# A change to a kernel

A Trainium2 kernel in raw Bass. Each change is traced through the code before it is run; then its result is given, and at the end why.

## The inputs

From the reference program:

~~~python
D_MODEL = 2048
BATCH = 1
SEQ = 256
DEPTH = 2
N_EVEN = (DEPTH + 1) // 2
N_ODD = DEPTH // 2
N_MEM = 256
ROPE_THETA = 500000.0
ROT_FRAC = 4
EPS = 1e-6
Q_BLOCK = 128
MLA_HEADS = 8
MLA_Q_RANK = 512
MLA_KV_RANK = 256
MLA_NOPE = 128
MLA_ROPE = 64
MLA_V = 128
MOBA_HEADS = 8
MOBA_DH = 128
MOBA_BLOCK = 256
MOBA_TOPK = 3
MOBA_QCHUNK = 32
SWA_HEADS = 16
SWA_KV_HEADS = 2
SWA_DH = 64
SWA_WINDOW = 128
DIL_HEADS = 6
DIL_DH = 128
DIL_PATTERNS = ((128, 1), (512, 4), (2048, 16))
MEM_HEADS = 4
MEM_DH = 128
MEMQ_W = MEM_HEADS * MEM_DH
EVEN_VW = MLA_HEADS * MLA_V + MOBA_HEADS * MOBA_DH + MEMQ_W
EVEN_SPLITS = (MLA_Q_RANK, MLA_KV_RANK, MLA_ROPE, 3 * MOBA_HEADS * MOBA_DH, MEMQ_W, EVEN_VW)
EVEN_IN = sum(EVEN_SPLITS)
ODD_VW = SWA_HEADS * SWA_DH + DIL_HEADS * DIL_DH + MEMQ_W
ODD_SPLITS = ((SWA_HEADS + 2 * SWA_KV_HEADS) * SWA_DH, 3 * DIL_HEADS * DIL_DH, MEMQ_W, ODD_VW)
ODD_IN = sum(ODD_SPLITS)
GRID_W = 64
CTX_LEN = 256
N_MIXERS = 2
N_LRU = (DEPTH + 1) // 2
def setup_inputs(seed=0):
    out = dict(first_inputs(seed))
    for name, value in second_inputs(seed + 1).items():
        if name != "x":
            out[name + "_2"] = value
    return out
def setup_inputs(seed=0):
    import zlib
    import numpy as np
    out = dict(_drawn_inputs(seed))
    spreads = {}
    factors = {'ev_norm_g': 8.0,
     'ev_q_norm_g': 8.0,
     'ev_kv_norm_g': 8.0,
     'ev_mem_norm_g': 8.0,
     'od_norm_g': 8.0,
     'od_sinks': 33.362,
     'od_mem_norm_g': 8.0,
     'final_norm_g': 2.807,
     'lru_conv_b_2': 3.117,
     'lru_gate_b_2': 25.695,
     'att_q_norm_2': 8.0,
     'att_k_norm_2': 8.0,
     'att_lambda_2': 6.981,
     'att_subln_2': 4.822}
    for name, (base, spread) in spreads.items():
        noise = np.random.default_rng([zlib.crc32(name.encode()), seed]).standard_normal(out[name].shape)
        drawn = base * np.exp(spread * noise) if base else spread * noise
        out[name] = __import__('jax').numpy.asarray(drawn.astype(out[name].dtype))
    for name, factor in factors.items():
        out[name] = (out[name] * factor).astype(out[name].dtype)
    return out
~~~

## The kernel

This version passes the check below. Parts that the changes do not touch are left out, as marked.

~~~python
import math
from contextlib import ExitStack
import numpy as np
import concourse.bass as bass
from concourse import mybir
F32 = mybir.dt.float32
F32R = mybir.dt.float32r
ACT = mybir.ActivationFunctionType
ALU = mybir.AluOpType
AX = mybir.AxisListType.X
P = 128
SEQ = 256
D = 2048
KT = D // P
TT = SEQ // P
EPS = 1e-6
NEG = -1e30
MLA_HEADS, MLA_QR, MLA_KVR, NOPE, ROPE, MLA_DV = 8, 512, 256, 128, 64, 128
# ... lines 19 to 22 left out
EV_CKV = MLA_QR
EV_KPE = EV_CKV + MLA_KVR
EV_LAT = EV_KPE + ROPE
EV_QKV = 0
EV_QM = EV_QKV + 3 * MOBA_HEADS * DH
EV_GATE = EV_QM + MEMW
EV_W = EV_GATE + EV_VW
# ... lines 30 to 38 left out
OD_GATE = OD_QM + MEMW
OD_VW = SWA_HEADS * SWA_DH + DIL_HEADS * DH + MEMW
OD_IN = OD_GATE + OD_VW
EV_QA = EV_QKV
EV_KVA = EV_QA + MLA_HEADS * (NOPE + ROPE)
# ... lines 44 to 47 left out
CHUNK = 512
SLOTS = 8
HIS = 4
UNIT = 2 * CHUNK
# ... lines 52 to 126 left out
MOBA = Heads("moba", "plain", EV_QKV, EV_QKV + 1024, EV_QKV + 2048, EV_GATE + EV_Y_B * P, EV_Y_B, "causal", SC128)
MLA = Heads("mla", "mla", EV_QA, EV_KVA, EV_KVA + NOPE, EV_GATE, 0, "causal", (NOPE + ROPE) ** -0.5)
SWA = [Heads(f"swa{j}", "swa", 512 * j, j, OD_VC + 64 * j, OD_GATE + 512 * j, 4 * j, "swa", SC64, sink=8 * j) for j in range(2)]
# ... lines 130 to 137 stand in the diff
        self.even = heads in (MEM_EV, MOBA, MLA)
MOD_UNITS = iter(range(8 * N_MOD))
def with_mod(units, pairs):
# ... lines 141 to 144 left out
    for k in range(n + 1):
        for _ in range(places.count(k)):
            out += [("mod", next(MOD_UNITS)), ("mod", next(MOD_UNITS))]
        out += units[k:k + 1]
    return out
def lay_turns(first, plan, units):
    turns, at = [], 0
    for j, (heads, i, counts, pairs) in enumerate(plan):
        gaps = []
# ... lines 154 to 177 left out
OD_TURNS = lay_turns(10, [(SWA[j], i, (1, 3, 2, 1), (0, 1, 1, 1)) for j in range(2) for i in range(4)]
# ... lines 179 to 182 left out
RING = []
# ... lines 184 to 214 left out
POS = {unit: at for at, unit in enumerate(RING)}
assert len(POS) == len(RING)
UNIT0 = {stage: POS[stage, 0] for stage in ("od_out", "lru_in", "lru_out", "att_in", "att_out")}
LO_BY = []
# ... lines 219 to 230 left out
SPLIT_UNITS = [U for U, by in enumerate(LO_BY) if by is not None]
# ... lines 232 to 246 left out
    return max(POS[stage, u] for u in range(c * units_of(stage), (c + 1) * units_of(stage))) + 1
# ... lines 248 to 251 left out
EVICTED = ([(stage, c) for stage in ("mkv0", "mkv1", "ev_a") for c in range(2)] + [("ev_b", c) for c in EV_PRE + EV_FILL]
           + [("uq", c) for c in range(3)] + [("ukv", c) for c in range(4)] + [("ev_b", 8)] + [("od_b", c) for c in OD_PRE + (8,) + OD_FILL] + [("od_c", 0)])
BANKS = {}
_turned = 0
for _g, _chunk in enumerate(EVICTED):
    if _g < 6:
        BANKS[_chunk] = (2 * (_g % 2), 2 * (_g % 2) + 1)
    elif _chunk == ("od_b", OD_PRE[0]):
        BANKS[_chunk] = (2, 7)
        _turned = 0
    else:
# ... lines 263 to 272 stand in the diff
    g = EVICTED.index((stage, c))
    held = [2 * e + w + 1 for e in range(g) for w in range(2) if BANKS[EVICTED[e]][w] == BANKS[stage, c][m]]
    return max(held) if held else 0
def rows_free(bank, before):
    return max(2 * e + w + 1 for e in range(EVICTED.index(before)) for w in range(2) if BANKS[EVICTED[e]][w] == bank)
# ... lines 278 to 286 left out
def value_chunk(turn):
# ... lines 288 to 290 left out
    if h is MLA:
        return "ukv", i
    return ("ev_b", 4 + i // 2) if h is MOBA else ("od_b", 6 if h is DIL else 2)
ROPES = ("kpe", "moba0", "moba1", "mla", "swa0", "swa1", "dil")
def roped(name):
    return ROPES.index(name) + 1
YT = [("ev", p, 4 + j % 4) for j, p in enumerate((8, 9))] + [("ev", p, 2 + p % 2) for p in (4, 5, 6, 7)] + [("ev", p, 6 + p % 2) for p in range(4)] \
# ... lines 298 to 304 stand in the diff
CTX_BEHIND = {27: (4,), 29: (5,), 31: (6,), 32: (7,), 33: (2,), 34: (0,), 35: (1, 3)}
def build(nc, t, consts, out):
    ctx = ExitStack()
    with ctx:
        def sb(name, shape, dtype=F32, owner=ctx):
            return owner.enter_context(nc.sbuf_tensor(name, shape, dtype))
        def sem(name):
            return ctx.enter_context(nc.semaphore(name))
        PS = ctx.enter_context(nc.psum_tensor("ps", [P, 8, CHUNK], F32))
        X = sb("x_res", [P, TT, D])
# ... lines 315 to 321 stand in the diff
        HS = sb("head_stats", [P, 2, 16])
        SC = sb("scalars", [P, 512])
        with ExitStack() as as_landed:
            RA = sb("ring", [P, SLOTS, UNIT], owner=as_landed)
        WL = sb("ring_lo", [P, SLOTS, UNIT], F32R)
        WH = sb("ring_hi", [P, HIS, UNIT], F32R)
        with ExitStack() as first:
            MKVB = sb("mem_kv", [P, 2 * TT * 2 * MEMW], owner=first)
            with ExitStack() as start:
                MEMB = sb("mem_rows", [P, TT * D], owner=start)
# ... lines 332 to 334 left out
            HB = sb("proj", [P, 12800], owner=first)
# ... lines 336 to 342 left out
        def raw(U, n=UNIT):
            return RA[:, U % SLOTS, 0:n]
        def high(U, n=UNIT):
            return WH[:, SPLIT_BEFORE[U] % HIS, 0:n]
        def low(U, n=UNIT):
# ... lines 348 to 363 left out
        ident = const("ident")
        SUBG, QG, KG, SINK = BC[:, 0:128], BC[:, 128:192], BC[:, 192:256], BC[:, 256:272]
        MKV = MKVB[:].rearrange("p (l t c) -> p l t c", l=2, t=TT)
        HE = HB[:, 0:TT * EV_W].rearrange("p (t c) -> p t c", c=EV_W)
        HO = HB[:, 0:TT * OD_IN].rearrange("p (t c) -> p t c", c=OD_IN)
        MEMX = MEMB[:].rearrange("p (t d) -> p t d", t=TT)
        GR = GRB[:].rearrange("p (v c) -> p v c", c=P)
        HQ = AR[:, 0:TT * EV_LAT].rearrange("p (t c) -> p t c", c=EV_LAT)
# ... lines 372 to 383 left out
        MODS_EV, MODS_OD = HB[:, TT * EV_W:TT * EV_W + CHUNK], a_qrt
# ... lines 385 to 395 left out
        LA = LAF.rearrange("p (d s) -> p d s", d=2)
        LW = LWF.rearrange("p (d s) -> p d s", d=2)
        LTAB = SC[:, 164:164 + 18 * 12].rearrange("p (k j) -> p k j", j=12)
# ... lines 399 to 404 stand in the diff
        G_LAT, G_CTX, G_ATT = BUF[:, 12288:14336], BUF[:, 14336:16384], BUF[:, 0:D]
        TMP_G = G_LAT.rearrange("p (j c) -> p j c", j=4)
        ONES = BUF[:, 17408:17536]
# ... lines 408 to 419 left out
        GACC = d_y[:, 3 * 1024:3 * 1024 + CHUNK]
        DSQ = BUF[:, 13312:16384]
        DT1, DT2 = d_qkt[:, 0:512], d_qkt[:, 512:1024]
        DS48, DS8 = SC[:, 0:48], SC[:, 48:56]
        DYH, DYL = FTH[:, :, 0:SEQ], FTL[:, :, 0:SEQ]
        s_mem = [sem(f"mem_landed{q}") for q in range(4)]
        s_first_rows = sem("first_vector_rows_loaded")
        s_const, s_consta, s_rows, s_x, s_bc, s_ctx, s_fg, s_cx2, s_out = map(sem, (
            "const_loaded", "first_const_loaded", "vector_rows_loaded", "x_loaded", "bcast_loaded",
# ... lines 429 to 435 stand in the diff
        s_rope, s_kpe, s_kpt = map(sem, ("rope_done", "kpe_transposed", "kpe_ready"))
        s_kd, s_kdt, s_kts, s_t1, s_qk, s_sc, s_sm, s_mx, s_ex, s_pt, s_pe, s_o, s_rl, s_ys, s_yt, s_yh, s_ye = map(sem, (
            "swa_keys_doubled", "swa_keys_transposed", "swa_keys_ready", "head_qk_transposed", "head_qk_ready", "head_scores",
            "head_masked", "head_max", "head_exp", "head_p_transposed", "head_p_ready", "head_out", "head_recip", "head_y",
            "y_pair_transposed", "y_pair_hi", "y_pair_lo"))
        s_sk, s_sk2, s_l2 = map(sem, ("sink_shifted", "sink_max", "sink_added"))
        s_mods, s_modt, s_modd, s_msc = map(sem, ("mod_rows_ready", "mod_summed", "mod_ready", "mod_scale_ready"))
        s_gm, s_gsum = map(sem, ("gate_mod_step", "gate_summed"))
        s_dve = sem("vector_step")
        s_lam, s_exl, s_ltab, s_xg, s_xn0, s_xn1 = map(sem, (
            "lru_decay_ready", "lru_exp_ready", "lru_table_ready", "x_times_final_g", "rows0_chunk_normalized", "rows1_chunk_normalized"))
        SQUARED = np.cumsum([2, 2, 4, 2, 2]).tolist()
        s_gw = [sem(f"gate_weights_landed{b}") for b in range(2)]
        s_ri = sem("last_gates_taken")
        s_cv, s_xc, s_gt, s_sg, s_gs, s_ab, s_w2a, s_w2, s_sqr, s_ix, s_b, s_sn, s_hsum, s_y, s_bv = map(sem, (
            "lru_conv_tap", "lru_conv", "lru_gates", "lru_sigmoids", "lru_silu", "lru_a", "lru_a2", "lru_1ma2", "lru_sqrt",
            "lru_ix", "lru_b", "lru_scan", "lru_sum", "lru_y", "lru_block_vectors"))
        s_yhi, s_ylo = map(sem, ("y_hi", "y_lo"))
        s_dg, s_gb, s_gbe = map(sem, ("gate_diag", "gate_bcast", "gate_bcast_ready"))
        s_dqe, s_dstep, s_tstep, s_pstep, s_dm, s_dp0, s_qn = map(sem, (
            "diff_chunk_evicted", "diff_head_step", "diff_tail_step", "diff_prep_step", "diff_qk_ms", "diff_qk_root", "diff_qk_normal"))
        s_e1, s_e2, s_e3, s_e4, s_e5, s_e8, s_e9, s_e10, s_e11, s_oe = map(sem, (
            "diff_qk_transposed", "diff_qk_ready", "diff_scores", "diff_max", "diff_exp", "diff_weights",
            "diff_w_transposed", "diff_w_ready", "diff_o", "diff_o_ready"))
        s_om, s_or, s_oy, s_dyt, s_dye = map(sem, ("diff_o_ms", "diff_o_root", "diff_y", "diff_y_transposed", "diff_y_ready"))
        s_osq = sem("diff_o_square")
# ... lines 462 to 469 left out
        def landed(U, i=None, per=0):
            return at(16 * (U // SLOTS + 1), i, 16 * per // SLOTS)
        def lo_made(U, i=None, per=0, turns=0):
# ... lines 473 to 475 left out
        def raw_free(U, i=None, per=0, turns=0):
            return s_wused, at(U + 1 - turns * per, i, per)
        @block.sync
        def _(sp):
            sp.dma_start(CST[:], consts[:, 0:NCONST_ALL]).then_inc(s_const, 16)
            def unit(U, w, k0, nk, col, n, i=None, per=0):
                dst = raw(U, nk * n).rearrange("p (k n) -> p k n", k=nk)
                cols = col if i is None else sp.snap(col)
# ... lines 484 to 494 left out
            def weights(U, stage, u):
                c, j = divmod(u, units_of(stage))
                if stage == "mod":
                    layer, chunk = MOD_CHUNK[c]
# ... lines 499 to 508 left out
            for U, (stage, u) in enumerate(RING[:FIRST_LOOPED]):
# ... lines 510 to 523 left out
                if U == 9:
                    sp.dma_start(SUBG, t["att_subln_2"][0].unsqueeze(0).to_broadcast([P, 128])).then_inc(s_bc, 16)
                    sp.dma_start(QG, t["att_q_norm_2"][0].unsqueeze(0).to_broadcast([P, 64])).then_inc(s_bc, 16)
                    sp.dma_start(KG, t["att_k_norm_2"][0].unsqueeze(0).to_broadcast([P, 64])).then_inc(s_bc, 16)
                    sp.dma_start(LV, t["att_lambda_2"][0].rearrange("a b -> (a b)").unsqueeze(0).to_broadcast([P, 256])).then_inc(s_bc, 16)
                    sp.dma_start(SINK, t["od_sinks"][0].unsqueeze(0).to_broadcast([P, 16])).then_inc(s_bc, 16)
# ... lines 530 to 574 left out
            for c in range(4):
                cols = slice(c * CHUNK, (c + 1) * CHUNK)
                if c < 3:
                    sp.wait_ge(s_re, RES0["att_out"] + c + 1)
                    sp.dma_start(ov[:, :, cols], X[:, :, cols]).then_inc(s_out, 16)
                else:
                    for tt in range(TT):
                        sp.wait_ge(s_re, RES0["att_out"] + 4 + tt)
                        sp.dma_start(ov[:, tt, cols], X[:, tt, cols]).then_inc(s_out, 16)
            sp.wait_ge(s_out, 80)
        @block.tensor
        def _(pe):
            def split_ready(U, i=None, per=0):
                pe.wait_ge(*lo_made(U, i, per))
            def multiply(U, k0, nk, kt, n, tiles, x, i=None, per=0, hold=None, order=None, tile_done=None):
# ... lines 590 to 595 left out
                for m, bank in tiles:
                    if hold is not None and m in hold:
                        pe.wait_ge(*hold[m])
# ... lines 599 to 604 left out
                mm.then_inc(s_wused, used_by(U))
# ... lines 606 to 609 left out
            def xt(k, m):
                cols = slice(k * SEQ + m * P, k * SEQ + (m + 1) * P)
                return ATH[:, cols], ATL[:, cols]
            def project(stage, u, x=xt):
                c, j = divmod(u, units_of(stage))
                hold = {m: (s_ge, bank_free(stage, c, m)) for m in range(TT) if bank_free(stage, c, m)} if j == 0 else None
# ... lines 616 to 622 left out
            def out_of_even(u):
                c, j = divmod(u, 10)
                banks = ((0, 1), (4, 5), (2, 6), (0, 1))[c]
                hold = {8: {m: (s_ge, evicted("ev_b", 8)) for m in range(TT)}, 20: {m: (s_ye, 10) for m in range(TT)},
                        30: {m: (s_re, RES0["ev_out"] + 1) for m in range(TT)}}.get(u)
                pe.wait_ge(s_ye, YT_AT["ev", j] + 1)
# ... lines 629 to 631 left out
            def to_features(rows, first=0, count=8, before=None):
                for j in range(first, first + count):
# ... lines 634 to 638 left out
                    for k in range(2):
                        for tt in range(TT):
                            col = (k * TT + tt) * P
                            mm = pe.transpose(PS[:, 4 + q % 4, col:col + P], rows(tt, 2 * j + k), ident)
                    mm.then_inc(s_xt, 1)
                    fills[0] += 1
            def tiles_of(rows):
                return lambda tt, k: rows[:, tt, k * P:(k + 1) * P]
            def features_ready(ahead=0):
                pe.wait_ge(s_xl, fills[0] - ahead)
# ... lines 649 to 670 stand in the diff
                bank = YT[j][2]
                H, gate = (HE, EV_GATE) if layer == "ev" else (HO, OD_GATE)
                before = [e for e in range(j) if YT[e][2] == bank]
                if before:
                    pe.wait_ge(s_ye, before[-1] + 1)
                for k in range(2):
                    for tt in range(TT):
                        c = gate + (2 * p + k) * P
                        mm = pe.transpose(PS[:, bank, (k * TT + tt) * P:(k * TT + tt + 1) * P], H[:, tt, c:c + P], ident)
# ... lines 680 to 690 left out
            def head_turn(turn):
                h, i, n0 = turn.heads, turn.i, 2 * turn.number
                H = HE if turn.even else HO
# ... lines 694 to 700 left out
                if h is MLA:
                    pe.wait_ge(s_ge, evicted("ukv", i))
                for a in range(1 if h.pair else 2):
# ... lines 704 to 706 left out
                    if not h.pair:
                        for tt in range(TT):
                            k = h.k + (2 * i + a) * kv_width
                            rows = H[:, tt, k:k + P] if h.mem is None else MKV[:, h.mem, tt, k:k + P]
# ... lines 711 to 753 left out
                for a in range(2):
                    pe.wait_ge(s_pe, n0 + a + 1)
                    v = h.v if h.pair else h.v + (2 * i + a) * kv_width
                    for tt in range(TT):
                        kts = [kt for kt, t_ in h.blocks if t_ == tt]
                        for kt in kts:
                            rows = H[:, kt, v:v + w] if h.mem is None else MKV[:, h.mem, kt, v:v + w]
                            mm = pe.matmul(PS[:, 6 + a, tt * P:tt * P + w], PT[:, a, h.p_at(kt, tt):h.p_at(kt, tt) + P], rows,
                                           start=(kt == 0), stop=(kt == kts[-1]))
                    mm.then_inc(s_o, 1)
                if turn is OD_TURNS[-1]:
                    y_transposes_of("od", 1)
                    y_transposes_of("od", 2)
# ... lines 767 to 773 stand in the diff
            pe.wait_ge(s_first_rows, 16 * len(VECTORS[0]))
            pe.transpose(PS[:, 2, 0:VEC_ROWS[0]], GR[0:VEC_ROWS[0], 0, :], ident[0:VEC_ROWS[0], 0:VEC_ROWS[0]]).then_inc(s_vt, 1)
            def mem0(k, m):
                return xt(k, m)
            def mem1(k, m):
                cols = slice(k * SEQ + m * P, k * SEQ + (m + 1) * P)
                return M1H[:, cols], M1L[:, cols]
# ... lines 781 to 783 left out
            for u in range(8):
# ... lines 785 to 787 left out
                if u == 4:
# ... lines 789 to 791 left out
                    mm.then_inc(s_vt, 1)
            pe.wait_ge(s_vec, 4)
# ... lines 794 to 804 left out
            project_chunk("ev_a", 0)
            project_chunk("ev_a", 1)
            project_chunk("ev_b", 6)
# ... lines 808 to 814 stand in the diff
            for tt in range(TT):
                mm = pe.transpose(PS[0:ROPE, 7, tt * P:(tt + 1) * P], HQ[:, tt, EV_KPE:EV_KPE + ROPE], ident)
            mm.then_inc(s_kpe, 1)
# ... lines 818 to 823 left out
            fill([("ukv", 0)])
# ... lines 825 to 828 left out
            pe.wait_ge(s_ye, 2)
# ... lines 830 to 838 left out
            pe.wait_ge(s_ye, 6)
            fill(OUT_MID)
            assert fills[0] == FEATURES_OD
            def x_added(c):
                return lambda j: pe.wait_ge(s_re, RES0["ev_out"] + c + 1)
# ... lines 844 to 850 left out
            pe.wait_ge(s_re, RES0["ev_out"] + 3)
# ... lines 852 to 864 left out
            for j in range(2):
                for tt in range(TT):
                    mm = pe.transpose(PS[:, 5, (j * TT + tt) * P:(j * TT + tt + 1) * P], KD[:, j, tt, :], ident)
            mm.then_inc(s_kdt, 1)
            for turn in OD_TURNS:
                head_turn(turn)
            def od_out(u):
                c, j = divmod(u, 9)
                hold = None
# ... lines 874 to 880 stand in the diff
                od_out(p)
                for q in (range(3, 5), range(5, 7), range(7, 9))[p] if p < 3 else ():
                    if q == 3:
# ... lines 884 to 887 left out
            for u in range(9, 27):
                od_out(u)
# ... lines 890 to 895 left out
            def lru_first(part, half, lat):
                U = UNIT0["lru_in"] + part * 2 + half
                split_ready(U)
                if not lat:
                    pe.wait_ge(s_xl, FEATURES_CTX + (4 if half else 8))
                    if part == 0:
                        pe.wait_ge(s_re, RES0["od_out"] + 3)
                    else:
                        pe.wait_ge(s_re, RES0["od_out"] + 4)
# ... lines 905 to 912 left out
                if lat:
                    mm.then_inc(s_wused, 1)
# ... lines 915 to 939 left out
            def lru_products(b, i=None):
                n = lambda plus: at(b + plus, i, 2)
                pe.wait_ge(s_xc, n(1))
                for part in range(2):
                    if part:
                        pe.wait_ge(s_gs, n(1))
                    for half in range(2):
# ... lines 947 to 954 left out
                        mm.then_inc(s_wused, 1)
# ... lines 956 to 977 left out
            for u in range(8):
# ... lines 979 to 982 left out
                multiply(UNIT0["lru_out"] + u, 2 * u, 2, KT, CHUNK, all_tiles(0), lru_y,
                         hold={m: (s_ri, m + 1) for m in range(4)} if u == 0 else None)
            for j in range(6, 8):
                gate_row(j, j % 4, j - 3)
            for u in range(8):
                multiply(UNIT0["lru_out"] + 8 + u, 2 * u, 2, KT, CHUNK, all_tiles(1), ft,
                         hold={m: (s_gbe, 5 + m) for m in range(4)} if u == 0 else None)
            pe.wait_ge(s_re, RES0["lru_out"] + 1)
            product("lru_out", 2, KT, CHUNK, all_tiles(2), ft)
            pe.wait_ge(s_re, RES0["lru_out"] + 2)
            product("lru_out", 3, KT, CHUNK, [(2, 2), (3, 3)], ft)
            lat = fills[0]
            def lat_normal(j):
                pe.wait_ge(s_re, RES0["lru_out"] + 3)
# ... lines 997 to 1004 left out
            def att_unit(i, u):
                part, v = divmod(u, 8)
                hold = None
# ... lines 1008 to 1012 left out
                elif part == 1:
                    tiles = [(m, m) for m in range(4)]
                    if v == 0:
                        hold = {0: (s_re, RES0["att_out"]) if first else (s_dqe, i * 4 + 4), 2: (s_dqe, i * 4 + 5)}
                elif part == 2:
                    tiles = [(m, 4 + m) for m in range(4)]
                    if v == 0 and not first:
                        hold = {0: (s_e5, i * 8 + 8), 2: (s_e10, i * 8 + 8), 3: (s_oe, i * 8 + 8)}
# ... lines 1021 to 1067 left out
            def y_transposes(i, bank):
                pe.wait_ge(s_oy, i + 1)
                for j in range(4):
                    for tt in range(TT):
                        col = (j % 2 * TT + tt) * P
                        mm = pe.transpose(PS[:, bank + j // 2, col:col + P], OS[:, tt, j * P:(j + 1) * P], ident)
                mm.then_inc(s_dyt, 1)
# ... lines 1075 to 1081 stand in the diff
                    att_unit(i, u)
                if heads:
                    pe.wait_ge(s_dqe, i * 4 + 6)
# ... lines 1085 to 1094 left out
            for u in range(8):
                if u == 0:
                    pe.wait_ge(s_re, RES0["att_out"] - 1)
# ... lines 1098 to 1158 left out
            for j in range(2 * OUT_AHEAD - 1, len(OUT_UNITS)):
                c, u = OUT_UNITS[j]
                if c >= 2 and u == 0:
                    pe.wait_ge(s_re, RES0["att_out"] + c - 1)
                out_unit(j)
        @block.scalar
        def _(act):
            row = 0
            for name, layer, n in VECTORS[0]:
                act.dma_start(GR[row:row + n, 0, :], t[name][layer].rearrange("(r c) -> r c", c=P)).then_inc(s_first_rows, 16)
                row += n
            def hi(U, n=UNIT, i=None, per=0):
                act.wait_ge(s_w[U % SLOTS], landed(U, i, per))
                if SPLIT_BEFORE[U] >= HIS:
                    act.wait_ge(s_wused, at(SPLIT_UNITS[SPLIT_BEFORE[U] - HIS] + 1, i, per))
                act.copy(high(U, n), raw(U, n)).then_inc(s_hi, 1)
# ... lines 1175 to 1190 left out
            sums = [0]
            def chunk_squares(tiles, sums_of, c, junk):
                for tt in range(TT):
                    if sums[0]:
                        act.wait_ge(s_sqc, sums[0])
# ... lines 1196 to 1212 left out
            def evict(stage, c):
                act.wait_ge(s_gd, EVICTED.index((stage, c)) + 1)
                r, j0, n, silu = {"mkv0": 0, "mkv1": 0, "ev_a": 1, "ev_b": 1, "uq": 2, "ukv": 2, "od_b": 3, "od_c": 3}[stage], 0, CHUNK, False
                cols = slice(c * CHUNK, (c + 1) * CHUNK)
                if stage in ("mkv0", "mkv1"):
                    rows = MKV[:, 0 if stage == "mkv0" else 1]
                elif stage == "ev_a":
                    rows, cols, n = HQ, slice(EV_CKV, EV_LAT) if c else slice(0, MLA_QR), EV_LAT - EV_CKV if c else MLA_QR
                elif stage == "ev_b":
                    rows, silu = HE, c >= EV_GATE // CHUNK
                elif stage == "uq":
                    rows, cols = HE, slice(EV_QA + c * CHUNK, EV_QA + (c + 1) * CHUNK)
                elif stage == "ukv":
                    rows, j0, cols = HE, 2, slice(EV_KVA + c * CHUNK, EV_KVA + (c + 1) * CHUNK)
                elif stage == "od_b":
                    rows, silu = HO, c >= OD_GATE // CHUNK
                else:
                    rows, silu, n, cols = HO, True, OD_IN % CHUNK, slice(OD_IN // CHUNK * CHUNK, OD_IN)
                if stage in ("uq", "od_b"):
                    act.wait_ge(s_rs, r + 1)
                for m in range(TT):
                    if m:
                        act.wait_ge(s_wused, multiplied(stage, c))
# ... lines 1236 to 1243 left out
            def y_hi_of(layer, p):
                j = YT_AT[layer, p]
                act.wait_ge(s_yt, j + 1)
                act.copy(ATH[:, 2 * p * SEQ:(2 * p + 2) * SEQ], PS[:, YT[j][2], :]).then_inc(s_yh, 1)
# ... lines 1248 to 1282 left out
            act.wait_ge(s_vec, 1)
# ... lines 1284 to 1300 left out
            for u in range(8, 16):
# ... lines 1302 to 1304 left out
                if u == 13:
                    act.wait_ge(s_cond, 1)
                    act.wait_ge(s_vec, 4)
                    act.activation(CS[:, 0:2 * KT].rearrange("p (k v) -> p k v", v=2), GT[:, VEC_AT["c_2"]:VEC_AT["c_2"] + 32].rearrange("p (v k) -> p k v", v=2), ACT.Silu).then_inc(s_cs, 1)
                if u == 15:
                    act.wait_ge(s_lam, 1)
                    act.activation(SC[:, 0:32], SC[:, 0:32], ACT.Exp, scale=-1.0)
                    act.activation(SC[:, 64:66], SC[:, 64:66], ACT.Exp).then_inc(s_exl, 1)
# ... lines 1313 to 1414 left out
            def rows1_normalized(c):
                cols = slice(c * CHUNK, (c + 1) * CHUNK)
# ... lines 1417 to 1477 left out
            def gate_rows_out(dest, j, bank):
                act.wait_ge(s_gb, j + 1)
                act.copy(dest[:, j % 4 * CHUNK:(j % 4 + 1) * CHUNK], PS[:, bank, :]).then_inc(s_gbe, 1)
# ... lines 1481 to 1489 left out
            def lru_squares(c):
                act.wait_ge(s_re, RES0["lru_out"] + c + 1)
# ... lines 1492 to 1499 left out
            act.wait_ge(s_re, RES0["lru_out"] + 4)
# ... lines 1501 to 1511 left out
            act.wait_ge(s_re, RES0["lru_out"] + 5)
# ... lines 1513 to 1518 left out
            def take_chunk(i, part, dest, tiles, bank, silu=False):
                if isinstance(i, int):
                    act.wait_ge(s_wused, att_at(i - silu, 8 * part + 7) + 1)
                else:
                    act.wait_ge(s_wused, i * ATT_RING + (att_at(i, 8 * part + 7) + 1 - (ATT_RING if silu else 0)))
# ... lines 1524 to 1633 left out
        def _(dve):
            steps = [0]
            def link(ins):
                steps[0] += 1
                ins.then_inc(s_dve, 1)
                dve.wait_ge(s_dve, steps[0])
# ... lines 1640 to 1661 left out
            def mean_square_of_chunks(r, sums_of, summed):
                dve.wait_ge(s_sqc, summed)
                link(dve.tensor_reduce(ST[:, r, 0:TT], sums_of, AX, ALU.add))
                dve.tensor_scalar(ST[:, r, 0:TT], ST[:, r, 0:TT], 1.0 / D, EPS, ALU.mult, ALU.add).then_inc(s_ms, 1)
# ... lines 1666 to 1680 left out
            def rope(name, x, table, rot, lead):
# ... lines 1682 to 1693 left out
                for tt in range(TT):
# ... lines 1695 to 1698 left out
                    link(dve.tensor_tensor(out=v, in0=ra, in1=rb, op=ALU.add))
                if name is not None:
                    dve.sem_inc(s_rope, 1)
            def residual_add(stage, c):
                dve.wait_ge(s_wused, multiplied(stage, c))
                for m in range(TT):
                    x = X[:, m, c * CHUNK:(c + 1) * CHUNK]
# ... lines 1706 to 1720 stand in the diff
                if (stage, u) in (("ev_b", 8 * 4 + 1), ("ev_b", 8 * 5 + 1)):
                    half = u // 8 - 4
                    dve.wait_ge(s_ge, evicted("ev_b", 2 + half))
                    rope(f"moba{half}", lambda tt: HE[:, tt, 0:2048].rearrange("p (z h c) -> p z h c", z=2, c=DH)[:, :, 4 * half:4 * half + 4, 0:32],
                         "r32", 32, (2, 4))
                elif (stage, u) == ("ukv", 0):
# ... lines 1727 to 1751 left out
            def y_lo_of(layer, p):
                j = YT_AT[layer, p]
                cols = slice(2 * p * SEQ, (2 * p + 2) * SEQ)
                dve.wait_ge(s_yh, j + 1)
                dve.tensor_tensor(out=ATL[:, cols], in0=PS[:, YT[j][2], :], in1=ATH[:, cols].bitcast(F32), op=ALU.subtract).then_inc(s_ye, 1)
            def head_turn(turn):
                h, i, n0 = turn.heads, turn.i, 2 * turn.number
                H = HE if turn.even else HO
# ... lines 1760 to 1796 left out
                for a in range(2):
                    dve.wait_ge(s_o, n0 + a + 1)
                    if h.pair:
                        dve.tensor_tensor(out=LS[:, a, :], in0=LS[:, a, :], in1=ES[:, a, :], op=ALU.add).then_inc(s_l2, 1)
# ... lines 1801 to 1817 left out
            dve.wait_ge(s_vt, 1)
            dve.tensor_copy(GT[:, 0:VEC_ROWS[0]], PS[:, 2, 0:VEC_ROWS[0]]).then_inc(s_vec, 1)
            x_hi = lambda j: ATH[:, j * 2 * SEQ:(j + 1) * 2 * SEQ]
            x_lo = lambda j: ATL[:, j * 2 * SEQ:(j + 1) * 2 * SEQ]
            mem_hi = lambda j: M1H[:, j * 2 * SEQ:(j + 1) * 2 * SEQ]
            mem_lo = lambda j: M1L[:, j * 2 * SEQ:(j + 1) * 2 * SEQ]
            for j in range(3):
                split_features(x_hi, x_lo, TMP_X, j, 1)
# ... lines 1826 to 1833 stand in the diff
            dve.wait_ge(s_vt, 2)
            for v, rows in enumerate(VEC_ROWS[1:], 1):
                dve.tensor_copy(GT[:, VEC_COL[v]:VEC_COL[v] + rows], PS[:, 3, v * P:v * P + rows]).then_inc(s_vec, 1)
            dve.wait_ge(s_vec, 4)
# ... lines 1838 to 1851 left out
            dve.tensor_reduce(SC[:, 64:66], LVP.rearrange("p (z c) -> p z c", z=2), AX, ALU.add).then_inc(s_lam, 1)
# ... lines 1853 to 1872 left out
            link(dve.tensor_scalar(acc, z2, 1.0 / 19, 1.0 / 17, ALU.mult, ALU.add))
            for k in range(15, 0, -2):
                link(dve.tensor_tensor(out=acc, in0=acc, in1=z2, op=ALU.mult))
                link(dve.tensor_scalar(acc, acc, 1.0 / k, None, ALU.add))
            link(dve.tensor_tensor(out=acc, in0=acc, in1=z, op=ALU.mult))
            link(dve.tensor_scalar(z, SC[:, 32:64], 0.0, None, ALU.max))
            link(dve.scalar_tensor_tensor(out=acc, in0=acc, scalar=2.0, in1=z, op0=ALU.mult, op1=ALU.add))
            lo_to(36)
            link(dve.memset(LTAB[:], 0.0))
            for first, n, src in ((0, 4, vec("lru_conv_w_2", 0, 64)), (4, 1, vec("lru_conv_b_2", 0, 16)), (5, 4, vec("lru_gate_b_2", 0, 64))):
# ... lines 1883 to 1888 stand in the diff
            rope("kpe", lambda tt: HQ[:, tt, EV_KPE:EV_KPE + ROPE].unsqueeze(1), "mla", ROPE, (1,))
            lo_to(58)
            mean_square(2, [(2, MLA_QR), (2, MLA_KVR)])
# ... lines 1892 to 1932 left out
            for turn in OD_TURNS:
                head_turn(turn)
            for p in range(3, 9, 2):
                follow([("od_out", (p - 3) // 2)])
# ... lines 1937 to 1943 stand in the diff
                    dve.scalar_tensor_tensor(out=MSC[:, 16 * j:16 * j + 16], in0=MODT[:, l, KT:2 * KT, w], scalar=1.0,
                                             in1=vec("norm_g_2", 16 * l, 16), op0=ALU.add, op1=ALU.mult).then_inc(s_msc, 1)
            def normalized(dest, rows, r, cols=slice(0, D)):
                dve.wait_ge(s_rs, r + 1)
                for tt in range(TT):
                    ins = dve.tensor_scalar(dest[:, tt, cols], rows[:, tt, cols], ST[:, r, tt:tt + 1], None, ALU.mult)
                ins.then_inc(s_xn, 1)
            O = SPLIT_BEFORE[UNIT0["od_out"]]
# ... lines 1952 to 1969 left out
            dve.wait_ge(s_re, RES0["od_out"] + 4)
# ... lines 1971 to 1987 left out
            def rows0_normalized(c):
                cols = slice(c * CHUNK, (c + 1) * CHUNK)
                dve.tensor_scalar(XN[:, 0, cols], XG[:, 0, cols], ST[:, 5, 2:3], None, ALU.mult).then_inc(s_xn0, 1)
# ... lines 1991 to 1999 left out
            def conv(n, b):
                dve.wait_ge(s_wused, n(0) * 4 + (UNIT0["lru_in"] + 2))
# ... lines 2002 to 2005 left out
                dve.tensor_scalar(xc, u, taps[:, 2:3], taps[:, 4:5], ALU.mult, ALU.add).then_inc(s_cv, 1)
# ... lines 2007 to 2011 left out
            def decays(n, b):
# ... lines 2013 to 2015 left out
                dve.scalar_tensor_tensor(out=LWF, in0=LTMP, scalar=1.0, in1=LWF, op0=ALU.add, op1=ALU.mult).then_inc(s_w2, 1)
                dve.tensor_tensor(out=SG, in0=PS[:, 2 + b, :], in1=SG, op=ALU.mult).then_inc(s_gs, 1)
            def recur(n):
# ... lines 2019 to 2030 left out
                dve.tensor_tensor(out=HSC[:, 0, :], in0=HSC[:, 0, :], in1=HSC[:, 1, :], op=ALU.add).then_inc(s_hsum, 1)
# ... lines 2032 to 2076 left out
            def gated_residual(stage, c, used, tiles, gates, bank, rows, scratch, again=0):
                cols = slice(c * CHUNK, (c + 1) * CHUNK)
                q = RES0[stage] + c + again
                dve.wait_ge(s_wused, used)
                dve.wait_ge(s_gbe, rows)
                dve.wait_ge(s_re, q)
# ... lines 2083 to 2085 left out
                dve.wait_ge(s_rh, q + 1 - RES0["lru_out"])
# ... lines 2087 to 2089 left out
                ins.then_inc(s_re, 1)
# ... lines 2091 to 2128 left out
                def link(ins):
                    done[0] += 1
                    ins.then_inc(s, 1)
                    dve.wait_ge(s, i * per + done[0])
# ... lines 2133 to 2138 left out
            def gate_mod(i, g):
# ... lines 2140 to 2145 left out
                for k in range(2 * g, 2 * g + 2):
                    rows, by, acc = raw(U)[:, k % 2 * CHUNK:(k % 2 + 1) * CHUNK], CS[:, 2 * k:2 * k + 1], GACC
# ... lines 2148 to 2161 left out
            def maxima(i, s, ahead=0):
                dve.wait_ge(s_e3, i * 8 + (8 * ahead + s + 1))
                dve.tensor_reduce(NM[:, s % 2, :], PS[:, 4:6, :], AX, ALU.max, negate=True).then_inc(s_e4, 1)
            def combine(i, s, link):
# ... lines 2166 to 2170 left out
                dve.scalar_tensor_tensor(out=DE[:, a, 0, :], in0=DE[:, a, 0, :], scalar=RL[:, a, 0:1], in1=DE[:, a, 1, :],
                                         op0=ALU.mult, op1=ALU.add).then_inc(s_e8, 1)
# ... lines 2173 to 2177 left out
            def outputs_square(i, link):
# ... lines 2179 to 2181 left out
                dve.tensor_scalar(DS8, DS8, 1.0 / P, EPS, ALU.mult, ALU.add).then_inc(s_om, 1)
# ... lines 2183 to 2190 left out
            def qk_square(i, link):
# ... lines 2192 to 2194 left out
                dve.tensor_scalar(DS48, DS48, 1.0 / ATT_DH, EPS, ALU.mult, ALU.add).then_inc(s_dm, 1)
# ... lines 2196 to 2202 left out
            def qk_rotate(tile, link):
                x = RQK[:, tile, :]
                cos = axial[:, tile % 2, 0].rearrange("p a y f -> p (a y f)").unsqueeze(1).to_broadcast([P, 8, ATT_DH])
                parts = lambda v: v.rearrange("p (h a y f) -> p h a y f", h=8, a=2, y=2)
# ... lines 2207 to 2336 left out
        def _(pool):
# ... lines 2338 to 2355 left out
            for c in range(3):
                cols = slice(c * CHUNK, (c + 1) * CHUNK)
# ... lines 2358 to 2400 left out
~~~

## The check

Each version is built for the chip and then run in the instruction-level simulator with its race detector on. The run must end, and the outputs must be finite and agree with the reference within bounds. A version can fail by a data race, a semaphore race, a deadlock, NaN or inf, wrong values, a read of memory that it has not written, or a refusal by the build. The simulator fills memory that was never written with NaN and refuses most reads of bytes that still belong to an earlier tile.

## Change 1, to the kernel above

~~~diff
--- before.py
+++ after.py
@@ -130,8 +130,15 @@
 DIL = Heads("dil", "plain", OD_QD, OD_KD, OD_VD, OD_GATE + OD_Y_D * P, OD_Y_D, "dil", SC128)
 MEM_OD = Heads("mem_od", "plain", OD_QM, 0, MEMW, OD_GATE + OD_Y_M * P, OD_Y_M, None, SC128, mem=1)
 N_MOD = 21
-MODS_OF_EVEN = 12
-MOD_CHUNK = [(0, m) for m in range(10)] + [(1, 11)] + [(1, m) for m in range(8)] + [(0, 10), (0, 11)]
+MOD_CHUNK = [(0, m) for m in range(12)] + [(1, m) for m in range(8)] + [(1, 11)]
+MOD_SLOTS = 4
+MOD_COLS = 2 * MOD_SLOTS
+N_ROUND = -(-N_MOD // MOD_SLOTS)
+ROUNDS_OF_EVEN = 3
+def round_chunks(r):
+    return range(r * MOD_SLOTS, min((r + 1) * MOD_SLOTS, N_MOD))
+def round_end(r):
+    return 8 * round_chunks(r)[-1] + 7
 class Turn:
     def __init__(self, number, heads, i, gaps):
         self.number, self.heads, self.i, self.gaps = number, heads, i, gaps
@@ -263,10 +270,10 @@
         BANKS[_chunk] = (_turned % 3, (_turned + 1) % 3)
         _turned += 2
 LAST_OF = {multiplied(*chunk) - 1: chunk for chunk in EVICTED}
-ROWS_BY = {next(s for s in SPLIT_UNITS if s > POS["mod", 8 * m + 7]): m for m in range(N_MOD)}
-SUMS_BY = {max(s for s in SPLIT_UNITS if s < POS["mod", 8 * m + 8]): m for m in range(N_MOD - 1)}
-SUMS_BY[POS[OD_TURNS[-1].gaps[1][1]]] = N_MOD - 1
-assert len(ROWS_BY) == len(SUMS_BY) == N_MOD and all(r <= s for r, s in zip(sorted(ROWS_BY), sorted(SUMS_BY)))
+ROWS_BY = {next(s for s in SPLIT_UNITS if s > POS["mod", round_end(r)]): r for r in range(N_ROUND)}
+SUMS_BY = {max(s for s in SPLIT_UNITS if s < POS["mod", round_end(r) + 1]): r for r in range(N_ROUND - 1)}
+SUMS_BY[POS[OD_TURNS[-1].gaps[1][1]]] = N_ROUND - 1
+assert len(ROWS_BY) == len(SUMS_BY) == N_ROUND and all(r <= s for r, s in zip(sorted(ROWS_BY), sorted(SUMS_BY)))
 def evicted(stage, c):
     return 2 * EVICTED.index((stage, c)) + 2
 def bank_free(stage, c, m):
@@ -298,7 +305,7 @@
     + [("od", p, (0, 4, 5, 2, 4, 5, 2, 4, 5)[p]) for p in range(9)]
 YT_AT = {(layer, p): j for j, (layer, p, _) in enumerate(YT)}
 RES0 = {"ev_out": 0, "od_out": 4, "lru_out": 8, "att_out": 13}
-MODS_BEFORE_MLA = sum(POS["mod", 8 * m + 7] < POS["ukv", 0] for m in range(N_MOD))
+ROUNDS_BEFORE_MLA = sum(POS["mod", round_end(r)] < POS["ukv", 0] for r in range(N_ROUND))
 FEATURES_LAT, FEATURES_OD, FEATURES_CTX = 24, 27, 35
 LAT_BEHIND = {2: (), 3: (0, 1), 4: (2, 3), 5: (4,), 6: (5, 6), 7: (7,)}
 ROWS_IN_KEYS = {5: (0, 1), 6: (2, 3), 7: (4, 5), 8: (6,), 9: (7,)}
@@ -315,7 +322,7 @@
         CST = sb("consts", [P, NCONST_ALL])
         GT = sb("vectors_t", [P, VEC_COL[-1]])
         CS = sb("cond_t", [P, 2 * KT + 32])
-        SEL = sb("row_sums", [P, 3])
+        SEL = sb("row_sums", [P, 1])
         MODT = sb("mod_t", [P, 2, 48, 2])
         BC = sb("bcast", [P, 272])
         ST = sb("stats", [P, 9, 4])
@@ -399,6 +406,7 @@
         BV = SC[:, 380:404].rearrange("p (b j) -> p b j", b=2)
         NSINK = SC[:, 404:436].rearrange("p (h t) -> p h t", t=TT)
         NLAM = SC[:, 436:437]
+        CZ = SC[:, 0:(KT + 1) * MOD_COLS - 2]
         SQX, SQL, SQC, SQG = (SC[:, j:j + 8].rearrange("p (t c) -> p t c", t=TT) for j in (72, 56, 64, 80))
         XG, JUNK_C = XN, BUF[:, 16384:16384 + CHUNK]
         MSC = SC[:, 440:504]
@@ -429,7 +437,7 @@
             "ctx_loaded", "final_g_loaded", "ctx_loaded_again", "out_stored"))
         s_w = [sem(f"weights_landed{j}") for j in range(SLOTS)]
         s_hi, s_lo, s_lop, s_wused = map(sem, ("weights_hi", "weights_lo_by_vector", "weights_lo_by_gpsimd", "weight_units_used"))
-        s_vt, s_vec, s_cond, s_cs = map(sem, ("vectors_transposed", "vectors_ready", "cond_hi", "cond_ready"))
+        s_vt, s_vec, s_cond, s_cs, s_cz = map(sem, ("vectors_transposed", "vectors_ready", "cond_hi", "cond_ready", "cond_spaced"))
         s_sq, s_sqc, s_ms, s_rt, s_rs = map(sem, ("squares_summed", "chunk_squares_summed", "mean_square", "root_taken", "rstd_ready"))
         s_xn, s_xt, s_tmp, s_xh, s_xl = map(sem, ("rows_normalized", "rows_transposed", "features_scaled", "features_hi", "features_lo"))
         s_gd, s_ge, s_rh, s_re = map(sem, ("chunk_first_tile_done", "chunk_evicted", "residual_gated", "residual_added"))
@@ -649,22 +657,21 @@
             MB = 3
             def fill_mod(u):
                 m, j = divmod(u, 8)
+                r, slot = divmod(m, MOD_SLOTS)
                 U = POS["mod", u]
-                if j == 0 and m:
-                    pe.wait_ge(s_modd, m)
+                if slot == 0 and j == 0 and r:
+                    pe.wait_ge(s_modd, r)
                 pe.wait_ge(s_w[U % SLOTS], landed(U))
                 for k in range(2 * j, 2 * j + 2):
-                    g = 32 * (k % 4)
-                    mm = pe.matmul(PS[g:g + 32, MB, :], CS[:, 2 * k:2 * k + 32], raw(U)[:, k % 2 * CHUNK:(k % 2 + 1) * CHUNK],
-                                   start=(k < 4), stop=(k >= KT - 4))
+                    g, first = 32 * (k % 4), (k + 1) * MOD_COLS - 2 - 2 * slot
+                    mm = pe.matmul(PS[g:g + MOD_COLS, MB, :], CZ[:, first:first + MOD_COLS], raw(U)[:, k % 2 * CHUNK:(k % 2 + 1) * CHUNK],
+                                   start=(slot == 0 and k < 4), stop=(m == round_chunks(r)[-1] and k >= KT - 4))
                 mm.then_inc(s_wused, 1)
-            def sum_mod(m, bank=MB):
-                pe.wait_ge(s_mods, m + 1)
-                if m:
-                    pe.wait_ge(s_modd, m)
-                rows = MODS_EV if m < MODS_OF_EVEN else MODS_OD
+            def sum_mod(r, bank=MB):
+                pe.wait_ge(s_mods, r + 1)
+                rows = MODS_EV if r < ROUNDS_OF_EVEN else MODS_OD
                 for j in range(4):
-                    mm = pe.matmul(PS[:, bank, 2 * j:2 * j + 2], rows[:, j * P:(j + 1) * P], SEL[:, 0:2], start=True, stop=True)
+                    mm = pe.transpose(PS[:, bank, j * P:(j + 1) * P], rows[:, j * P:(j + 1) * P], ident)
                 mm.then_inc(s_modt, 1)
             def y_transposes_of(layer, p):
                 j = YT_AT[layer, p]
@@ -767,7 +774,7 @@
                 fill(turn.gaps[3])
                 if turn is MLA_TURNS[1]:
                     pe.wait_ge(s_ge, evicted("ukv", 3))
-                    pe.wait_ge(s_mods, MODS_BEFORE_MLA)
+                    pe.wait_ge(s_mods, ROUNDS_BEFORE_MLA)
                     y_transposes_of("ev", 4)
                     y_transposes_of("ev", 5)
             pe.wait_ge(s_const, 16)
@@ -808,7 +815,7 @@
             pe.wait_ge(s_ge, evicted("ev_a", 1))
             assert fills[0] == FEATURES_LAT
             to_features(tiles_of(HQ), 0, 3)
-            pe.wait_ge(s_cs, 1)
+            pe.wait_ge(s_cz, 1)
             fill(EV_SECOND)
             pe.wait_ge(s_rope, roped("kpe"))
             pe.wait_ge(s_tmp, FEATURES_LAT + 3)
@@ -874,7 +881,7 @@
                 if u == 0:
                     hold = {1: (s_ge, evicted("od_c", 0))}
                 elif j == 0:
-                    hold = {m: (s_re, RES0["od_out"] + c - 1) for m in range(TT)} if c >= 2 else {0: (s_ye, len(YT)), 1: (s_modd, N_MOD)}
+                    hold = {m: (s_re, RES0["od_out"] + c - 1) for m in range(TT)} if c >= 2 else {0: (s_ye, len(YT)), 1: (s_modd, N_ROUND)}
                 multiply(POS["od_out", u], 2 * j, 2, 18, CHUNK, [(m, 2 * (c % 2) + m) for m in range(TT)], xt, hold=hold)
             for p in range(9):
                 pe.wait_ge(s_ye, YT_AT["od", p] + 1)
@@ -1075,7 +1082,7 @@
             def gate_sums(i):
                 pe.wait_ge(s_gm, i * 16 + 16)
                 for k in range(4):
-                    mm = pe.matmul(PS[:, 7, 2 * P + k:2 * P + k + 1], GACC[:, k * P:(k + 1) * P], SEL[:, 2:3], start=True, stop=True)
+                    mm = pe.matmul(PS[:, 7, 2 * P + k:2 * P + k + 1], GACC[:, k * P:(k + 1) * P], SEL[:, 0:1], start=True, stop=True)
                 mm.then_inc(s_gsum, 1)
             def projections_behind(i, heads):
                 for u in range(16, 24):
@@ -1706,15 +1713,21 @@
                     bank = 4 + m if (stage, c) == ("ev_out", 1) else 2 * (c % 2) + m if stage == "od_out" else ((0, 1), None, (2, 6), (0, 1))[c][m]
                     ins = dve.tensor_tensor(out=x, in0=PS[:, bank, :], in1=x, op=ALU.add)
                 ins.then_inc(s_re, 1)
-            def mod_rows(m):
-                dve.wait_ge(s_wused, POS["mod", 8 * m + 7] + 1)
-                dve.tensor_copy(MODS_EV if m < MODS_OF_EVEN else MODS_OD, PS[:, 3, :]).then_inc(s_mods, 1)
-            def mod_columns(m, bank=3):
-                dve.wait_ge(s_modt, m + 1)
-                layer, c = MOD_CHUNK[m]
+            def mod_rows(r):
+                dve.wait_ge(s_wused, POS["mod", round_end(r)] + 1)
+                dve.tensor_copy(MODS_EV if r < ROUNDS_OF_EVEN else MODS_OD, PS[:, 3, :]).then_inc(s_mods, 1)
+            def mod_columns(r, bank=3):
+                dve.wait_ge(s_modt, r + 1)
+                n = len(round_chunks(r))
+                layer, c = MOD_CHUNK[round_chunks(r)[0]]
                 first = VEC_AT["mod_b_2"] + 48 * layer + 4 * c
-                sums = PS[:, bank, 0:8].rearrange("p (k w) -> p k w", w=2)
-                dve.tensor_tensor(out=MODT[:, layer, 4 * c:4 * c + 4, :], in0=sums, in1=GT[:, first:first + 4].unsqueeze(2).to_broadcast([P, 4, 2]),
+                cols = MODT[:, layer, 4 * c:4 * c + 4 * n, :]
+                parts = PS[:, bank, :].rearrange("p (b g q) -> p b g q", b=4, g=4)
+                for w in range(2):
+                    ins = dve.tensor_reduce(cols[:, :, w].rearrange("p (s b) -> p s b", b=4),
+                                            parts[:, :, :, w:2 * n:2].rearrange("p b g s -> p s b g"), AX, ALU.add)
+                link(ins)
+                dve.tensor_tensor(out=cols, in0=cols, in1=GT[:, first:first + 4 * n].unsqueeze(2).to_broadcast([P, 4 * n, 2]),
                                   op=ALU.add).then_inc(s_modd, 1)
             def ropes_behind(stage, u):
                 heads = lambda H, first, end, c: (lambda tt: H[:, tt, first:end].rearrange("p (h c) -> p h c", c=c))
@@ -1826,8 +1839,7 @@
                 lo_to(j + 1)
             dve.memset(CS[:], 0.0).then_inc(s_cond, 1)
             dve.wait_ge(s_const, 16)
-            dve.tensor_reduce(SEL[:, 0:2], ident.rearrange("p (g w) -> p w g", g=4)[:, 0:2, :], AX, ALU.add)
-            dve.memset(SEL[:, 2:3], 1.0)
+            dve.memset(SEL[:], 1.0)
             for u in range(5):
                 split_features(x_hi, x_lo, TMP_X, 3 + u, 1)
                 lo_to(4 + u)
@@ -1883,6 +1895,10 @@
                 dve.tensor_copy(LTAB[:, 0:KT, first:first + n], src.rearrange("p (j k) -> p k j", j=n))
             link(dve.tensor_scalar(LTAB[:, 0:KT, 9:11], acc.rearrange("p (d k) -> p k d", d=2), -LRU_C, None, ALU.mult))
             dve.sem_inc(s_ltab, 1)
+            link(dve.memset(CZ, 0.0))
+            dve.wait_ge(s_cs, 1)
+            dve.tensor_copy(CZ[:, MOD_COLS - 2:].rearrange("p (k q) -> p k q", q=MOD_COLS)[:, :, 0:2],
+                            CS[:, 0:2 * KT].rearrange("p (k v) -> p k v", v=2)).then_inc(s_cz, 1)
             lo_to(52)
             dve.wait_ge(s_consta, 16)
             dve.wait_ge(s_ge, evicted("ev_a", 1))
@@ -1937,7 +1953,7 @@
                 y_lo_of("od", p)
                 y_lo_of("od", p + 1)
             follow([("od_out", u) for u in range(3, 6)])
-            dve.wait_ge(s_modd, N_MOD)
+            dve.wait_ge(s_modd, N_ROUND)
             for l in range(2):
                 for w in range(2):
                     j = 2 * l + w
~~~

### Trace

1. The hunks, in order.
   - `MOD_CHUNK` is reordered and rounds of `MOD_SLOTS = 4` appear.
   - `ROWS_BY`, `SUMS_BY` and the before-MLA count are keyed by round.
   - `SEL` shrinks to one column.
   - `CZ = SC[:, 0:134]` is a new view, with semaphore `s_cz`.
   - `fill_mod` and `sum_mod` are rewritten on bank 3.
   - The MLA wait uses `ROUNDS_BEFORE_MLA`.
   - The `s_cs` wait on PE becomes `s_cz`.
   - The `od_out` hold and a DVE wait use `N_ROUND`.
   - `gate_sums` reads `SEL[:, 0:1]`.
   - `mod_rows` and `mod_columns` are rewritten, and `SEL` is set to 1.
   - DVE builds `CZ`.

2. Rounds. `N_ROUND = ceil(21/4) = 6`. Rounds 0 to 2 are layer 0, m = 0..11. Round 3 is layer 1, m = 0..3; round 4 is layer 1, m = 4..7; round 5 is the single chunk (1, 11). `round_end` gives units 31, 63, 95, 127, 159, 167. The old list covered the same 21 pairs, so no column of `MODT` is lost. Each round lies in one layer with consecutive chunks, which `MODT[:, layer, 4 * c:4 * c + 4 * n, :]` needs.

3. Does the `CZ` window select the right columns? Data sits at 6 + 8k and 7 + 8k. The window starts at 8k + 6 - 2·slot and is 8 wide. For k=0, slot=3 it is [0, 8), with data at local 6 and 7. For k=7, slot=1 it is [60, 68), with data 62 and 63 at local 2 and 3; neighbouring data is at 54 and 70, outside. For k=15, slot=0 it is [126, 134), which ends exactly at the view's end. Data falls at row 2·slot + w and zeros elsewhere. `CZ[:, 6:]` is 128 columns, so the rearrange with q=8 divides.

4. Accumulation bits. Slot 0 with k=0..3 has `start` true, once in each quadrant g = 0, 32, 64, 96. The Trainium skill's PSUM page says that such a matmul clears the bank's bits in the quadrants it writes, so quadrant 1's start leaves quadrant 0 alone. k=4 adds in quadrant 0. Slot 1, k=0 has no start: bits are set, so it adds zeros to rows 0 and 1 and its data to rows 2 and 3, which held zero from slot 0's start. Slot 3 behaves likewise. Round 5 stops at m=20. Correct sums result if nothing else writes bank 3 inside a round.

5. Rows 8 to 31 of each quadrant are no longer written, yet `tensor_copy(..., PS[:, 3, :])` reads all of them. Are they written at all? For `_g < 6` the `BANKS` formula gives (2, 3) at odd g, so `ev_a` chunk 1 (g=5) fills all 128 partitions of bank 3, and PE waits `evicted("ev_a", 1)` before `EV_SECOND`. The stale rows are finite. Later rounds find transposes there, also finite. The transpose moves those rows to columns that `mod_columns` skips. NaN is not introduced.

6. Transpose and reduction. `rows[:, j*P:(j+1)*P]` goes to columns j·128 + row. `parts` is [p, b, g, q]; the slice `w:2*n:2` takes rows w, w+2, and so on, one for each slot. The reduced axis is g, last after the rearrange. Output is [p, s, b], landing at 4·(c+s)+b. For round 5, n=1 and the slice is a single column. There are three free dims, one PSUM input and an fp32 SBUF output, which is legal. Two reductions run; only the second is linked. DVE is strict FIFO by the skill, and the linked completion comes from the later one, so the add reads both.

7. Semaphores of a round. `fill_mod` at slot 0, j 0, waits `s_modd >= r`. `sum_mod` waits `s_mods >= r+1`, which `mod_rows(r)` gives after `POS["mod", round_end(r)] + 1` units. The removed `s_modd >= m` in `sum_mod` is covered: the round's own first unit already waited for r. The end waits use 6, and six increments of `s_modd` exist. `SUMS_BY` places each sum before the next round's first unit, so no cycle appears there. The helper that dispatches on these dicts is left out, but it takes keys whose values are now rounds.

8. Building `CZ`. The linked memset follows the linked `LTAB` multiply, so DVE scratch reads are over. ACT's `Exp` on `SC[:, 0:32]` and `SC[:, 64:66]` reads and writes inside `CZ`. The final `LTAB` values derive from the `Exp` on `SC[:, 0:32]`, and the consumer lines around 1853 are left out; `s_exl` exists for that order. `s_cs` is awaited before the copy, and ACT issues it at u 13, before the `Exp` at u 15. PE's `s_cz` wait stands before `EV_SECOND`; DVE raises it before `lo_to(52)`, before its wait on `ev_a`. The split units DVE needs up to there lie behind earlier PE work. No cycle shows.

9. Is `SC[:, 0:134]` written while PE still reads `CZ`? `DS48` and `DS8` belong to the last attention, after all mods. `SQX` (72), `SQL`, `SQC` and `SQG` also overlap. `lru_squares` runs behind `lru_out`. `JUNK_C` lies in `BUF`, a late-stage buffer. Where `SQX` is first written is left out. `SQUARED` has five full-width groups, and nine rows of `ST` leave four chunked ones. That fits `SQX` for the norm after `od_out`, beside `SQG`, with the odd input normalised by a full square. After `od_out` chunk 1 waited on `s_modd` 6, the mods are over. This is an inference, and a risk remains.

10. Bank 3 inside a round. `YT` gives ev pairs 5 and 7 bank 3 (`2 + p % 2`). These transposes start at `MLA_TURNS[1]` after `s_mods >= ROUNDS_BEFORE_MLA`. A round open across that point would lose its partial sums. The old code had the same hazard for an open chunk, so its boundary there fell on a chunk. Does it fall on a multiple of four? The `s_ye >= 6` wait before `fill(OUT_MID)` suggests mods resume there once bank 3 is released. `MODS_OF_EVEN` was 12, which is three rounds exactly, and SWA turns carry 3 pairs each, so 24 pairs or 6 chunks there. The ring lines giving the count before MLA are left out. Nothing printed shows an open round.

11. Other banks. `out_of_even` uses 0, 1, 4, 5, 2, 6 and later evictions use 0, 1, 2 and (2, 7), so bank 3 stays free for long rounds. `od_out` chunk 1 tile 1 uses bank 3 and holds on `s_modd` 6. The od `YT` banks are 0, 4, 5, 2. `sum_mod` now writes all 512 columns instead of 8; with the default bank 3 that is harmless, since the rows were copied first. A call with another bank would be in left-out lines.

12. `SEL` as one column of ones serves `gate_sums`; both old users of columns 0 and 1 are gone. `CS` is still read by `gate_mod` and keeps its content.

13. Weighing. The arithmetic, bits, counts and shapes close on the printed lines. The riskiest new access is the long-lived accumulation in bank 3 against ev pairs 5 and 7, closed only as far as `ROUNDS_BEFORE_MLA` falls on a round's end. Second is `CZ` over `SQX`. The forecast is a pass, with wrong values as the main alternative.

Verdict before the run: it passes the check (chance of passing: 62 in 100).

### Result

The version passed the check. It also gave the right result on a Trainium2 chip.

## Why change 1 passed

A near version deadlocked:

~~~text
DeadlockException: Deadlock detected!
simulate(): machine quiescent with 30 timeline(s) still parked — deadlock:
  core 0 I-1036: parked on SemWait { wait: SyncWait { sync_type: semaphore, id: 125, ant_name: Some("weight_units_used"), wait_mode: sem_ge_imm, wait_value: Some(476), wait_reg: None }, receive_overhead_ns: 0 }
  core 0 I-14145: parked on SemWait { wait: SyncWait { sync_type: semaphore, id: 125, ant_name: Some("weight_units_used"), wait_mode: sem_ge_imm, wait_value: Some(476), wait_reg: None }, receive_overhead_ns: 8 }
[cut]
~~~

From that version to this one:

~~~diff
--- before.py
+++ after.py
@@ -1954,5 +1954,5 @@
                 y_lo_of("od", p + 1)
             follow([("od_out", u) for u in range(3, 6)])
-            dve.wait_ge(s_modd, N_MOD)
+            dve.wait_ge(s_modd, N_ROUND)
             for l in range(2):
                 for w in range(2):
~~~

The counts of `s_modd` changed scale: `mod_columns(r)` increments it once for each round, and `N_ROUND` is -(-21 // 4) = 6. Every wait on it had to move from chunks to rounds. The DVE wait after `follow([("od_out", u) for u in range(3, 6)])` now reads `dve.wait_ge(s_modd, N_ROUND)`, so the sixth increment meets it. The PE hold `1: (s_modd, N_ROUND)` does the same for bank 3.

The near version differs only in that DVE wait: `N_MOD`, which is 21. Six increments never reach 21, so DVE stops before it writes `MSC`. Before the change the same line was right, because there was one increment for each of 21 chunks.

The printed message names `weight_units_used` at 476, not `mod_ready`. Likely those two timelines wait for PE, which lacks work that DVE would have produced after its blocked wait; the rest of the message is cut. The deciding rule, that a wait above the total number of increments never ends, comes from the code.

The data path holds too: the `CZ` window puts each slot in its own two rows, and `start` is set only at slot 0 with k < 4. The PSUM page says that this clears bits over the bank and the quadrants written, so later slots add.

The trace in hindsight. Step 7 decided the counting risk: "The end waits use 6, and six increments of `s_modd` exist". Steps 3 and 4 recount correctly.

Step 5 is false in "(g=5) fills all 128 partitions of bank 3": `ev_a` chunk 1 writes EV_LAT - EV_CKV = 320 columns of each partition. The other 192 columns are covered by the 512-wide `mkv` chunks at g=1 and g=3, so the finding stands.

Steps 7 (dispatch), 8 (`s_exl` order), 9 (`SQX`'s first write, a guess) and 10 (the round boundary before MLA) rested on left-out lines. The simulator pass settles these for that run, and the chip result was right; it shows no failure from a round split by pairs 5 and 7 or from `CZ` overwritten early.

To carry over. When a change makes a semaphore count groups instead of items, list every wait on it, on every engine, and compare each constant with the new total of increments.
